# A change to a kernel

A Trainium2 kernel in raw Bass. Each change is traced through the code before it is run; then its result is given, and at the end why.

## The inputs

From the reference program:

~~~python
D_MODEL = 1024
BATCH = 1
SEQ = 512
DEPTH = 2
N_A = DEPTH // 2
N_B = DEPTH - N_A
N_HEADS = 16
HEAD_DIM = D_MODEL // N_HEADS
D_FF = 4 * D_MODEL
CONV_W = 3
Q_BLOCK = 128
N_MOD = 6
EPS = 1e-6
kernel_name = "yoco_shortconv_fox_adaln_trunk"
_drawn_inputs = setup_inputs
def setup_inputs(seed: int = 0) -> dict:
    key = jax.random.key(seed)
    ks = jax.random.split(key, 24)
    D, H, hd, FF = D_MODEL, N_HEADS, HEAD_DIM, D_FF
    nrm = lambda k, shape, s: jax.random.normal(k, shape, jnp.float32) * s
    gain = lambda k, shape: 1.0 + 0.05 * jax.random.normal(k, shape, jnp.float32)
    return {
        "x": nrm(ks[0], (BATCH, SEQ, D), 1.0),
        "c": nrm(ks[1], (BATCH, D), 1.0),
        "ada_w": nrm(ks[2], (DEPTH, D, N_MOD * D), 0.5 * D ** -0.5),
        "ada_b": nrm(ks[3], (DEPTH, N_MOD * D), 0.1),
        "norm_mix_g": gain(ks[4], (DEPTH, D)),
        "norm_mlp_g": gain(ks[5], (DEPTH, D)),
        "sc_w_in": nrm(ks[6], (N_A, D, 3 * D), D ** -0.5),
        "sc_conv": nrm(ks[7], (N_A, CONV_W, D), CONV_W ** -0.5),
        "sc_w_out": nrm(ks[8], (N_A, D, D), D ** -0.5),
        "kv_norm_g": gain(ks[9], (D,)),
        "w_kv": nrm(ks[10], (D, 2 * D), D ** -0.5),
        "k_norm_g": gain(ks[11], (hd,)),
        "w_f": nrm(ks[12], (D, H), 0.5 * D ** -0.5),
        "b_f": jax.random.uniform(ks[13], (H,), jnp.float32, 1.0, 6.0),
        "q_w": nrm(ks[14], (N_B, D, D), D ** -0.5),
        "q_norm_g": gain(ks[15], (N_B, hd)),
        "o_w": nrm(ks[16], (N_B, D, D), D ** -0.5),
        "mlp_w1": nrm(ks[17], (DEPTH, D, FF), D ** -0.5),
        "mlp_w2": nrm(ks[18], (DEPTH, FF, D), FF ** -0.5),
    }
def setup_inputs(seed=0):
    import zlib
    import numpy as np
    out = dict(_drawn_inputs(seed))
    spreads = {}
    factors = {'kv_norm_g': 8.0, 'k_norm_g': 8.0, 'w_f': 8.0, 'q_norm_g': 8.0}
    for name, (base, spread) in spreads.items():
        noise = np.random.default_rng([zlib.crc32(name.encode()), seed]).standard_normal(out[name].shape)
        drawn = base * np.exp(spread * noise) if base else spread * noise
        out[name] = __import__('jax').numpy.asarray(drawn.astype(out[name].dtype))
    for name, factor in factors.items():
        out[name] = (out[name] * factor).astype(out[name].dtype)
    return out
~~~

## The kernel

This version passes the check below. Parts that the changes do not touch are left out, as marked.

~~~python
from contextlib import ExitStack
import concourse.bass as bass
from concourse import mybir
F32 = mybir.dt.float32
F32R = mybir.dt.float32r
BF16 = mybir.dt.bfloat16
ALU = mybir.AluOpType
ACT = mybir.ActivationFunctionType
AX_X = mybir.AxisListType.X
P = 128
D = 1024
T = 512
KT = D // P
TT = T // P
FF = 4 * D
CH = FF // D
HEADS = 16
# ... lines 18 to 22 left out
WIN = 0
WOUT = WIN + 3 * KT
MLP0 = WOUT + KT
KVQ = MLP0 + 2 * CH * KT
OUT = KVQ + 3 * KT
MLP1 = OUT + KT
BLOCKS = MLP1 + 2 * CH * KT
GROUP = 4
# ... lines 31 to 34 left out
KVQ_BANK = {"q": 0, "k": 1, "v": 2}
MISC = 3
R_C, R_MIX, R_MLP, R_CONV, R_KV, R_KN, R_QN = 0, 8, 24, 40, 64, 72, 73
ROWS = 74
# ... lines 39 to 44 left out
def yoco_trunk(nc, x_in, c_in, ada_w, ada_b, norm_mix_g, norm_mlp_g, sc_w_in, sc_conv, sc_w_out,
# ... lines 46 to 71 left out
    h_hi, h_lo = stacked(region_h, [("h_hi", act3, F32R), ("h_lo", act3, F32R)])
    region_g = region(2 * size(act3, F32))
    g_hi, g_lo = stacked(region_g, [("g_hi", act3, F32R), ("g_lo", act3, F32R)])
# ... lines 75 to 85 left out
    o_hi, o_lo = stacked(region_o, [("o_hi", act3, F32R), ("o_lo", act3, F32R)])
# ... lines 87 to 91 left out
    wf_hi, wf_lo, wf_raw, fg_u, fg_l, fg_a, fg_b, fg_p = stacked(region_o, [
# ... lines 93 to 97 left out
    w_hi = new("w_hi", [P, 2, KT, P], F32R)
    w_lo = new("w_lo", [P, 2, KT, P], F32R)
    rms = new("rms", [P, T], F32)
    ssum = new("ssum", [P, T], F32)
    ta = new("ta", [P, 2, T], F32)
    tb = new("tb", [P, 2, T], F32)
    tc = new("tc", [P, 2, T], F32)
    ty = new("ty", [P, 2, T], F32)
    tv = new("tv", [P, T], F32)
    ident = new("ident", [P, P], F32)
    ones = new("ones", [P, P], F32)
# ... lines 109 to 115 left out
    cols = new("cols", [P, ROWS], F32)
    ada_bias = new("ada_bias", [P, 2 * NMOD * KT], F32)
    mod = new("mod", [P, 2 * NMOD * KT], F32)
    gains = new("gains", [P, 4, KT], F32)
# ... lines 120 to 122 left out
    eps_col = new("eps_col", [P, 1], F32)
# ... lines 124 to 128 left out
    def mcol(layer, part, j):
        k = (layer * NMOD + part) * KT
        return mod[:, k + j:k + j + 1] if isinstance(j, int) else mod[:, bass.ds(j + k, 1)]
# ... lines 132 to 135 left out
    with ExitStack() as ctx:
        bank = [ctx.enter_context(nc.psum_tensor(f"bank{i}", [P, T], F32)) for i in range(8)]
        def sem(name):
            return ctx.enter_context(nc.semaphore(name))
        rows_in = sem("rows_in")
        x_loaded = sem("x_loaded")
        wf_loaded = sem("wf_loaded")
# ... lines 143 to 156 left out
        ada_pool = sem("ada_pool")
        ada_turned = sem("ada_turned")
        ada_red = sem("ada_red")
        mod_ok = sem("mod_ok")
# ... lines 161 to 166 stand in the diff
        norm_v = sem("norm_v")
        norm_ok = sem("norm_ok")
        xn_ok = sem("xn_ok")
        hf_ok = sem("hf_ok")
        hh_ok = sem("hh_ok")
        h_ok = sem("h_ok")
        hi_ok = sem("hi_ok")
        lo_ok = sem("lo_ok")
        pe_done = sem("pe_done")
        bank_free = sem("bank_free")
# ... lines 177 to 182 left out
        g_ok = sem("g_ok")
# ... lines 184 to 194 left out
        wf_hi_ok = sem("wf_hi_ok")
        wf_ok = sem("wf_ok")
        wf_zero = sem("wf_zero")
        fg_pe = sem("fg_pe")
# ... lines 199 to 211 left out
        o_hi_ok = sem("o_hi_ok")
        o_ok = sem("o_ok")
        y_turned = sem("y_turned")
        y_ok = sem("y_ok")
# ... lines 216 to 222 stand in the diff
        C_IDENT, C_EPS, C_ONES, C_IDENT_B, C_MASK, C_HEAD, C_PICK, C_NEG_F = 1, 2, 3, 4, 5, 7, 8, 9
        @block.sync
        def _(sp):
            def rows(first, src):
# ... lines 227 to 259 left out
            def mlp(layer, first):
                w1 = mlp_w1[layer].rearrange("(k p) n -> p k n", p=P)
                w2 = mlp_w2[layer].rearrange("(k p) n -> p k n", p=P)
                with sp.Fori(0, CH) as c:
                    pairs(KT * c + first // 2, KT // 2,
                          lambda i: w1[:, :, bass.ds(c * D + i * (2 * P), 2 * P)])
                    pairs(KT * c + (first + KT) // 2, KT // 2,
                          lambda i: w2[:, bass.ds(c * KT, KT), bass.ds(i * (2 * P), 2 * P)])
# ... lines 268 to 274 left out
            for (kind, j), b in BLOCK_OF.items():
                half, slot = b % 2, b // 2 % 2
# ... lines 277 to 291 left out
        def _(pool):
            steps = [0]
            def link(ins):
                steps[0] += 1
                ins.then_inc(pool_step, 1)
                pool.wait_ge(pool_step, steps[0])
# ... lines 298 to 313 left out
            def load(i):
                layer, k, c0, n = todo[i]
# ... lines 316 to 321 left out
            after(pool.affine_select(out=mask_b[:], in_=mask_b[:], compare_op=ALU.is_ge, fill=MASKED,
                                     base=0, pattern=[[-1, P]], channel_multiplier=1), consts)
# ... lines 324 to 328 left out
            for part in range(3):
                one = pool.affine_select(out=pick[:], in_=pick[:], compare_op=ALU.not_equal, fill=1.0,
                                         base=-32 * part, pattern=[[-1, HEADS], [0, P]],
# ... lines 332 to 365 left out
            half = T // 2
# ... lines 367 to 369 left out
            src, dst, shift = fg_a, fg_b, 1
            while shift < T:
                add = pool.tensor_tensor(dst[:, half:], src[:, half:],
                                         src[:, half - shift:half + T - shift], ALU.add)
                link(add)
                src, dst, shift = dst, src, 2 * shift
            f = src[:, half:]
            link(pool.tensor_copy(neg_f[0:HEADS, :], f))
            link(pool.tensor_tensor(fg_u[:], f, neg_f[0:HEADS, :], ALU.subtract))
            link(pool.tensor_copy(neg_f[32:32 + HEADS, :], fg_u[:]))
            link(pool.tensor_copy(fg_p[:], fg_u[:]))
            pool.tensor_tensor(neg_f[64:64 + HEADS, :], fg_u[:], fg_p[:], ALU.subtract).then_inc(fg_ok, 1)
# ... lines 382 to 395 stand in the diff
                    pe.wait_ge(bank_free, 4 * g + jj - 3)
                b, s, out = 4 * g + jj, jj % 2, bank[jj]
                if between:
                    part_of(b, s, out, hi, lo, range(0, 4), ready)
                    between()
                    last = part_of(b, s, out, hi, lo, range(4, KT), ready)
                else:
                    last = part_of(b, s, out, hi, lo, range(KT), ready)
                last.then_inc(pe_done, 1)
            def layer(first, n, hi, lo, ready):
# ... lines 406 to 414 stand in the diff
                        pe.wait_ge(ada_red, n - 3)
                    for i in range(4):
                        c = (ADA_ORDER[n] % ADA_L1) * 4 + i
                        t = turn(bank[4 + n % 4][:, i * P:(i + 1) * P], ada_acc[:, c * P:(c + 1) * P], ident[:])
                    t.then_inc(ada_turned, 1)
# ... lines 420 to 425 left out
            for j in range(KT):
                if j >= 4:
                    pe.wait_ge(x_ok, j - 3)
# ... lines 429 to 435 stand in the diff
            ada_turn(0, ADA_HALF)
            pe.wait_ge(x_ok, KT)
            first_h = lambda k: pe.wait_ge(h_ok, H_MIX0 + k + 1)
            for jj in range(2):
                part_of(jj, jj, bank[jj], h_hi, h_lo, range(0, KT // 2), first_h if jj == 0 else None)
            pe.wait_ge(ada_used, 2 * KT)
            ada_turn(ADA_HALF, ADA_GATE)
            for jj in range(2):
                part_of(jj, jj, bank[jj], h_hi, h_lo, range(KT // 2, KT), first_h if jj == 0 else None).then_inc(pe_done, 1)
            for jj in range(2, GROUP):
                dense(0, jj, h_hi, h_lo)
            layer(1, 3 * KT // GROUP - 1, h_hi, h_lo, None)
            pe.wait_ge(ada_pool, KT)
            ada_turn(ADA_GATE, ADA_MLP)
            for jj in range(GROUP):
# ... lines 451 to 483 stand in the diff
                    if j >= 2:
                        pe.wait_ge(y_ok, j - 1)
                    for t in range(TT):
# ... lines 487 to 500 stand in the diff
                hi, lo = (g_hi, g_lo) if kind == "q" else (h_hi, h_lo)
                last = part_of(b, b % 2, bank[KVQ_BANK[kind]], hi, lo, tiles, ready)
                if tiles[-1] == KT - 1:
                    last.then_inc(pe_done, 1)
# ... lines 505 to 513 left out
            def logits(h):
                hi, lo = q_pad[h % 2]
# ... lines 516 to 540 left out
            def output(h):
# ... lines 542 to 548 left out
                def add(v, kt, t, first=False, end=False):
# ... lines 550 to 552 left out
                for kt in range(1, TT):
                    add(v_hi, kt, pt_hi)
                    add(v_hi, kt, pt_lo)
                    add(v_lo, kt, pt_hi)
                add(v_hi, 0, pt_lo)
# ... lines 558 to 573 stand in the diff
            kvq("q", 0, EARLY, lambda k: pe.wait_ge(h_ok, H_Q + k + 1))
            pe.wait_ge(hn_v, 1)
            v_turn(0)
            kvq("q", 0, LATE, lambda k: pe.wait_ge(h_ok, H_Q + k + 1))
# ... lines 578 to 581 left out
            for i in range(KT):
# ... lines 583 to 605 left out
                if nxt < KT:
                    kvq("v", nxt, range(0, 3))
                turn_probs(2 * i + 1)
                if nxt < KT:
                    kvq("v", nxt, range(3, KT))
# ... lines 611 to 619 stand in the diff
        def _(act):
            steps = [0]
            go = nc.scalar.activation
            def link(ins):
                steps[0] += 1
                ins.then_inc(act_step, 1)
                act.wait_ge(act_step, steps[0])
            def split(g, jj):
                g, jj = g + jj // GROUP, jj % GROUP
                s, pair = jj % 2, jj // 2
                if isinstance(g, int) and 4 * g + jj in BLOCK_OF.values() and s:
                    act.wait_ge(half_in[pair], 16 * (g - KVQ // 4) + 16)
                else:
                    act.wait_ge(raw_in[pair], 16 * g + 16)
                if not isinstance(g, int) or 4 * g + jj >= 2:
                    act.wait_ge(pe_done, 4 * g + jj - 1)
                go(w_hi[:, s, :, :], raw[:, pair, :, s * P:(s + 1) * P], ACT.Copy).then_inc(hi_ok, 1)
            def groups(first, n, step, written_out=False):
                if written_out:
                    for j in range(n * GROUP):
                        step(first + j // GROUP, j % GROUP, j)
                    return
                with act.Fori(0, n) as i:
                    for jj in range(GROUP):
                        step(i + first, jj, 4 * i + jj)
            def square_tile(m, j, s):
# ... lines 646 to 663 stand in the diff
            for j in range(KT):
                act.wait_ge(x_turned, j + 1)
                go(x[:, j, :], bank[j % 4][:], ACT.Copy).then_inc(x_ok, 1)
# ... lines 667 to 673 stand in the diff
                if j % (KT // 2) == 0:
                    act.wait_ge(mod_ok, M_HALF if j == 0 else M_MIX0)
                h_tile(H_MIX0 + j, j, h_hi, gains[:, 0, j:j + 1], mcol(0, 0, j))
            def step_cg(g, jj, j):
                split(g, jj + 2)
                act.wait_ge(pe_done, 4 * g + jj + 1)
                go(z[:, bass.ds(j, 1), CONV - 1:] if not isinstance(j, int) else z[:, j:j + 1, CONV - 1:],
                   bank[jj][:].rearrange("p (a t) -> p a t", a=1), ACT.Copy).then_inc(bank_free, 1)
            def step_xv(g, jj, j):
                split(g, jj + 2)
            def step_bg(g, jj, j):
                act.wait_ge(bank_free, 4 * g + jj - 1)
                z_t = z[:, bass.ds(j, 1), CONV - 1:] if not isinstance(j, int) else z[:, j:j + 1, CONV - 1:]
                go(ta[:, jj % 2, :].rearrange("p (a t) -> p a t", a=1), z_t, ACT.Copy,
                   scale=col(cols, j + (R_CONV + 2 * KT))).then_inc(conv0, 1)
                split(g, jj + 2)
                act.wait_ge(bank_free, 4 * g + jj + 1)
                go(tile3(g_hi, j), tb[:, jj % 2, :], ACT.Copy).then_inc(g_hi_ok, 1)
# ... lines 692 to 710 stand in the diff
                        act.wait_ge(pe_done, 4 * g + jj + 1)
                        act.wait_ge(bank_free, 4 * g + jj)
                        act.wait_ge(g_ok, KT * c + j + (g_base - 1))
                        go(ta[:, jj % 2, :], bank[jj][:], ACT.Relu).then_inc(bank_free, 1)
                        act.wait_ge(bank_free, 4 * g + jj + 1)
                        go(tile3(g_hi, j), ta[:, jj % 2, :], ACT.Square).then_inc(g_hi_ok, 1)
                    return step
                def step_down(g, jj, j):
                    split(g, jj + 2)
                def step_final(g, jj, j):
                    if j < KT - 2:
                        split(g, jj + 2)
                    if j:
                        y_tile(j - 1)
                def y_tile(j):
                    act.wait_ge(y_turned, j + 1)
                    go(y_rows[:, j, :, :], bank[4 + j % 2][:].rearrange("p (t f) -> p t f", f=P),
                       ACT.Copy).then_inc(y_ok, 1)
                g0 = first // GROUP
                with act.Fori(0, CH - 1) as c:
                    groups(4 * c + g0, 2, step_up(c))
                    groups(4 * c + (g0 + 2), 2, step_down)
                c = CH - 1
                groups(4 * c + g0, 2, step_up(c))
                act.wait_ge(g_ok, g_base + KT * CH)
                if final:
# ... lines 737 to 750 stand in the diff
            link(go(fg_l[:], fg_l[:], ACT.Exp, scale=-1.0))
            go(fg_l[:], fg_l[:], ACT.Ln, bias=ones[0:HEADS, 0:1]).then_inc(fg_act, 1)
            def after_block(kind, j):
                b = BLOCK_OF[kind, j] + 2
                split(b // GROUP, b % GROUP)
            def head_square(kind, j):
                act.wait_ge(pe_done, BLOCK_OF[kind, j] + 1)
# ... lines 758 to 788 left out
            def q_high(h):
                half = h % 2
# ... lines 791 to 795 left out
            def exponentials(h):
                for i, qt in enumerate(Q_TILES):
# ... lines 798 to 804 left out
                    go(probs[:, P_OFF[qt]:P_OFF[qt] + n], bank[at_bank][:, c0:c0 + n], ACT.Exp,
                       bias=neg_max[:, s:s + 1], accum_out=p_sum[:, s:s + 1]).then_inc(exp_ok, 1)
            def probs_high(h):
                for i in range(3):
# ... lines 809 to 812 left out
                    go(pt_hi[:, first:first + n, :],
                       bank[4 + i][:, 0:n * P].rearrange("p (b c) -> p b c", c=P),
                       ACT.Copy).then_inc(pt_hi_ok, 1)
            def out_high(h):
# ... lines 817 to 823 stand in the diff
                    h_tile(H_Q + j, j, g_hi, gains[:, 2, j:j + 1], mcol(1, 0, j))
            query_input(0, KT // 2)
            head_square("k", 0)
# ... lines 827 to 838 left out
            for i in range(KT):
# ... lines 840 to 858 left out
                if nxt < KT:
                    k_high(nxt)
                    after_block("k", nxt)
# ... lines 862 to 872 stand in the diff
            tt, stt, ts = nc.vector.tensor_tensor, nc.vector.scalar_tensor_tensor, nc.vector.tensor_scalar
            def link(ins):
                steps[0] += 1
                ins.then_inc(vec_step, 1)
                dve.wait_ge(vec_step, steps[0])
            def split(g, jj):
                g, jj = g + jj // GROUP, jj % GROUP
                s, pair = jj % 2, jj // 2
                dve.wait_ge(hi_ok, 4 * g + jj + 1)
                tt(w_lo[:, s, :, :], raw[:, pair, :, s * P:(s + 1) * P], w_hi[:, s, :, :],
                   ALU.subtract).then_inc(lo_ok, 1)
            def groups(first, n, step, written_out=False, j0=0):
                if written_out:
                    for j in range(n * GROUP):
                        step(first + j // GROUP, j % GROUP, j0 + j)
                    return
                with dve.Fori(0, n) as i:
                    for jj in range(GROUP):
                        step(i + first, jj, 4 * i + jj)
            def add_square(m, s):
                dve.wait_ge(sq_ok, m + 1)
                if not isinstance(m, int) or m:
                    dve.wait_ge(ss_ok, m)
                tt(ssum[:], ssum[:], tb[:, s, :], ALU.add).then_inc(ss_ok, 1)
            def refine_start(dst, y):
                link(stt(out=dst, in0=y, scalar=-0.5, in1=y, op0=ALU.mult, op1=ALU.mult))
# ... lines 899 to 916 stand in the diff
                for j in range(first, last):
# ... lines 918 to 923 stand in the diff
                    dve.wait_ge(ada_turned, n + 1)
                    nc.vector.tensor_reduce(mod[:, 4 * g:4 * g + 4], bank[4 + n % 4][:].rearrange("p (a b) -> p a b", b=P),
                                            AX_X, ALU.add).then_inc(ada_red, 1)
                dve.wait_ge(ada_red, last)
                for n in range(first, last):
                    part = slice(4 * ADA_ORDER[n], 4 * ADA_ORDER[n] + 4)
                    done = tt(mod[:, part], mod[:, part], ada_bias[:, part], ALU.add)
                link(done)
            def gain(n, layer, part, row, tiles=(0, KT)):
                k = (layer * NMOD + part) * KT
                return stt(out=gains[:, n, tiles[0]:tiles[1]], in0=mod[:, k + tiles[0]:k + tiles[1]], scalar=1.0,
                           in1=cols[:, row + tiles[0]:row + tiles[1]], op0=ALU.add, op1=ALU.mult)
# ... lines 936 to 947 left out
            nc.vector.tensor_copy(cols[:], bank[7][:, 0:ROWS]).then_inc(cols_ok, 1)
# ... lines 949 to 954 left out
            tt(c_act[:], cols[:, R_C:R_C + KT], c_tmp[:], ALU.mult).then_inc(c_ok, 1)
            link(ts(q_gain[:], cols[:, R_QN:R_QN + 1], HD ** -0.5, None, ALU.mult))
            link(nc.vector.memset(ssum[:], 0.0))
            dve.wait_ge(c_ok, 1)
# ... lines 959 to 965 stand in the diff
            gain(0, 0, 1, R_MIX, (0, KT // 2)).then_inc(mod_ok, 1)
            split(0, 0)
            make_h(H_MIX0, h_hi, h_lo, 0, KT // 2)
            split(0, 1)
# ... lines 970 to 972 left out
            gain(0, 0, 1, R_MIX, (KT // 2, KT)).then_inc(mod_ok, 1)
# ... lines 974 to 1001 left out
            def step_proj(layer, part, base):
                def step(g, jj, j):
                    split(g, jj + 2)
                    dve.wait_ge(pe_done, 4 * g + jj + 1)
                    dve.wait_ge(bank_free, 4 * g + jj)
                    stt(out=tile3(x, j), in0=bank[jj][:], scalar=mcol(layer, part, j), in1=tile3(x, j),
                        op0=ALU.mult, op1=ALU.add).then_inc(bank_free, 1)
                    if base:
                        add_square(j + base, jj % 2)
# ... lines 1011 to 1024 stand in the diff
                        split(g, jj + 2)
                        dve.wait_ge(bank_free, 4 * g + jj + 1)
                        tt(tb[:, s, :], ta[:, s, :], ta[:, s, :], ALU.mult).then_inc(g_a, 1)
                        dve.wait_ge(g_a, KT * c + j + (g_base - KT + 1))
                        dve.wait_ge(g_hi_ok, KT * c + j + (g_base + 1))
                        tt(tile3(g_lo, j), tb[:, s, :], tile3(g_hi, j), ALU.subtract).then_inc(g_ok, 1)
                    return step
                def step_final(g, jj, j):
                    if j < KT - 2:
                        split(g, jj + 2)
                    dve.wait_ge(pe_done, 4 * g + jj + 1)
                    dve.wait_ge(bank_free, 4 * g + jj)
                    stt(out=x[:, j, :], in0=bank[jj][:], scalar=mcol(layer, 5, j), in1=x[:, j, :],
                        op0=ALU.mult, op1=ALU.add).then_inc(bank_free, 1)
                g0 = first // GROUP
# ... lines 1040 to 1043 left out
                if final:
                    groups(4 * c + g0, 2, step_up(c))
                    groups(4 * c + g0 + 2, 2, step_final, True)
                    return
                ada_reduce(ADA_L1, ADA_L1 + 4)
# ... lines 1049 to 1063 stand in the diff
            def root_of(kind):
                return (tc[:, 0, :], ty[:, 0, :]) if kind == "q" else (tv[:], ty[:, 1, :])
            def head_norm(kind, j):
                v, y = root_of(kind)
# ... lines 1068 to 1083 left out
            def q_low(h):
                own = slice((h % 2) * HD, (h % 2 + 1) * HD)
                hi, lo = q_pad[h % 2]
# ... lines 1087 to 1147 left out
                    after_block("k", nxt)
                    q_low(2 * nxt + 1)
            out_low(HEADS - 1)
            dve.wait_ge(normed, 2 * KT)
# ... lines 1152 to 1161 stand in the diff
    import numpy as np
    import concourse.bacc as bacc
    from concourse.bass_utils import run_bass_kernel_spmd
    nc = bacc.Bacc("TRN2", target_bir_lowering=False, num_devices=1)
# ... lines 1166 to 1174 left out
~~~

## The check

Each version is built for the chip and then run in the instruction-level simulator with its race detector on. The run must end, and the outputs must be finite and agree with the reference within bounds. A version can fail by a data race, a semaphore race, a deadlock, NaN or inf, wrong values, a read of memory that it has not written, or a refusal by the build. The simulator fills memory that was never written with NaN and refuses most reads of bytes that still belong to an earlier tile.

## Change 1, to the kernel above

~~~diff
--- before.py
+++ after.py
@@ -161,6 +161,9 @@
         x_turned = sem("x_turned")
         x_ok = sem("x_ok")
         sq_ok = sem("sq_ok")
+        half_done = sem("half_done")
+        half_ok = sem("half_ok")
+        sq_half = sem("sq_half")
         ss_ok = sem("ss_ok")
         norm_pe = sem("norm_pe")
         norm_y = sem("norm_y")
@@ -216,7 +219,12 @@
         block = ctx.enter_context(nc.Block())
         G_CONV, G_MLP0 = 0, KT
         G_MLP1 = KT + CH * KT
-        H_MIX0, H_MLP0, H_KV, H_Q, H_MLP1 = 0, 8, 16, 24, 32
+        H_MIX0, H_MLP0, H_KV, H_Q, H_MLP1 = 0, KT, 3 * KT, 5 * KT, 6 * KT
+        HALF = [slice(0, T // 2), slice(T // 2, T)]
+        ALL = slice(0, T)
+        SQ = [0, KT, 2 * KT - 1, 3 * KT - 2]
+        def norm_no(n, half):
+            return 2 * n - 1 + half if n else 0
         ADA_ORDER = [0, 2, 1, 3] + list(range(4, 2 * NMOD * KT // 4))
         ADA_HALF, ADA_GATE, ADA_MLP, ADA_GATE2, ADA_L1, ADA_ALL = 2, 4, 6, 10, 12, 24
         M_HALF, M_MIX0, M_MLP0, M_MIX1 = 1, 2, 3, 4
@@ -382,14 +390,16 @@
         @block.tensor
         def _(pe):
             mm, turn = nc.tensor.matmul, nc.tensor.transpose
-            def part_of(b, s, out, hi, lo, tiles, ready=None):
+            def products(out, weights_hi, weights_lo, hi, lo, k, cols=ALL):
+                mm(out[:, cols], weights_hi, hi[:, k, cols], start=(k == 0), stop=False)
+                mm(out[:, cols], weights_hi, lo[:, k, cols], start=False, stop=False)
+                return mm(out[:, cols], weights_lo, hi[:, k, cols], start=False, stop=(k == KT - 1))
+            def part_of(b, s, out, hi, lo, tiles, ready=None, cols=ALL):
                 pe.wait_ge(lo_ok, b + 1)
                 for k in tiles:
                     if ready:
                         ready(k)
-                    mm(out[:], w_hi[:, s, k, :], hi[:, k, :], start=(k == 0), stop=False)
-                    mm(out[:], w_hi[:, s, k, :], lo[:, k, :], start=False, stop=False)
-                    last = mm(out[:], w_lo[:, s, k, :], hi[:, k, :], start=False, stop=(k == KT - 1))
+                    last = products(out, w_hi[:, s, k, :], w_lo[:, s, k, :], hi, lo, k, cols)
                 return last
             def dense(g, jj, hi, lo, ready=None, between=None):
                 if not isinstance(g, int) or g > 0:
@@ -406,9 +416,37 @@
                 with pe.Fori(0, n) as i:
                     for jj in range(GROUP):
                         dense(i + first, jj, hi, lo, ready if jj == 0 else None)
-            def norm_sum(n):
-                pe.wait_ge(ss_ok, KT * (n + 1))
-                mm(bank[4][:], ones[:], ssum[:], start=True, stop=True).then_inc(norm_pe, 1)
+            def norm_sum(n, half):
+                out, cols = bank[4 + half][:, 0:T // 2], HALF[half]
+                pe.wait_ge(ss_ok, SQ[n] + KT - 1)
+                mm(out, ones[:], ssum[:, cols], start=True, stop=False)
+                pe.wait_ge(sq_half, norm_no(n, half))
+                mm(out, ones[:], tb[:, 1, cols], start=False, stop=True).then_inc(norm_pe, 1)
+            def last_block(b, hi, lo, n):
+                pe.wait_ge(bank_free, b - 3)
+                part_of(b, b % 2, bank[3], hi, lo, range(KT), cols=HALF[0]).then_inc(half_done, 1)
+                part_of(b, b % 2, bank[7], hi, lo, range(0, 3), cols=HALF[1])
+                norm_sum(n, 0)
+                part_of(b, b % 2, bank[7], hi, lo, range(3, KT), cols=HALF[1]).then_inc(pe_done, 1)
+                norm_sum(n, 1)
+            def first_pair(base, targets):
+                def step(which, half, k):
+                    out, weights_hi, weights_lo, done = targets[which]
+                    pe.wait_ge(h_ok, base + half * KT + k + 1)
+                    last = products(out, weights_hi(k), weights_lo(k), h_hi, h_lo, k, HALF[half])
+                    if half and k == KT - 1:
+                        last.then_inc(done, 1)
+                for k in range(KT):
+                    step(0, 0, k)
+                    step(1, 0, k)
+                lag = 3
+                for k in range(KT + lag):
+                    if k < KT:
+                        step(0, 1, k)
+                    if k >= lag:
+                        step(1, 1, k - lag)
+            def block_target(b, out):
+                return out, lambda k: w_hi[:, b % 2, k, :], lambda k: w_lo[:, b % 2, k, :], pe_done
             def ada_turn(first, last):
                 for n in range(first, last):
                     if n >= 4:
@@ -429,7 +467,8 @@
                 for t in range(TT):
                     v = turn(bank[j % 4][:, t * P:(t + 1) * P], x_rows[:, t, j * P:(j + 1) * P], ident[:])
                 v.then_inc(x_turned, 1)
-            norm_sum(0)
+            pe.wait_ge(ss_ok, KT)
+            mm(bank[4][:], ones[:], ssum[:], start=True, stop=True).then_inc(norm_pe, 1)
             pe.wait_ge(ada_used, KT)
             pe.wait_ge(norm_v, 1)
             pe.wait_ge(cols_ok, 2)
@@ -451,33 +490,39 @@
                 dense(WOUT // GROUP, jj, g_hi, g_lo, (lambda k: pe.wait_ge(g_ok, G_CONV + k + 1)) if jj == 0 else None)
             pe.wait_ge(ada_pool, 3 * KT)
             ada_turn(ADA_MLP, ADA_GATE2)
-            for jj in range(GROUP):
+            for jj in range(GROUP - 1):
                 dense(WOUT // GROUP + 1, jj, g_hi, g_lo)
+            pe.wait_ge(ada_red, ADA_GATE2)
+            last_block(WOUT + KT - 1, g_hi, g_lo, 1)
+            pe.wait_ge(ada_pool, 4 * KT)
+            pe.wait_ge(bank_free, MLP0)
+            ada_turn(ADA_GATE2, ADA_L1)
             def mlp(first, h_base, g_base, final):
-                def chunk(c, between=None):
-                    g = first // GROUP + 4 * c
-                    layer(g, 2, h_hi, h_lo, lambda k: pe.wait_ge(h_ok, h_base + k + 1))
-                    ready = lambda k: pe.wait_ge(g_ok, g_base + KT * c + k + 1)
-                    if between is None:
-                        layer(g + 2, 2, g_hi, g_lo, ready)
-                        return
-                    for j in range(KT):
-                        dense(g + 2 + j // GROUP, j % GROUP, g_hi, g_lo, ready if j == 0 else None,
-                              between(j - 1) if j else None)
-                with pe.Fori(0, CH - 1) as c:
-                    chunk(c)
-                if final:
-                    chunk(CH - 1, y_turn)
-                    return
-                pe.wait_ge(ada_pool, 7 * KT)
-                ada_turn(ADA_L1, ADA_L1 + 4)
-                g = first // GROUP + 4 * (CH - 1)
-                layer(g, 2, h_hi, h_lo, None)
-                for i in range(2):
-                    ada_turn(ADA_L1 + 4 * (i + 1), ADA_L1 + 4 * (i + 2))
-                    for jj in range(GROUP):
-                        dense(g + 2 + i, jj, g_hi, g_lo,
-                              (lambda k: pe.wait_ge(g_ok, g_base + KT * (CH - 1) + k + 1)) if i + jj == 0 else None)
+                def up(c):
+                    layer(first // GROUP + 4 * c, 2, h_hi, h_lo, None)
+                def down_ready(c):
+                    return lambda k: pe.wait_ge(g_ok, g_base + KT * c + k + 1)
+                g = first // GROUP
+                pe.wait_ge(bank_free, first)
+                pe.wait_ge(lo_ok, first + 2)
+                first_pair(h_base, [block_target(first + i, bank[i]) for i in range(2)])
+                for jj in range(2, 2 * GROUP):
+                    dense(g + jj // GROUP, jj % GROUP, h_hi, h_lo)
+                layer(g + 2, 2, g_hi, g_lo, down_ready(0))
+                with pe.Fori(1, CH - 1) as c:
+                    up(c)
+                    layer(4 * c + (g + 2), 2, g_hi, g_lo, down_ready(c))
+                if not final:
+                    pe.wait_ge(ada_pool, 7 * KT)
+                    ada_turn(ADA_L1, ADA_L1 + 4)
+                up(CH - 1)
+                ready = down_ready(CH - 1)
+                for j in range(KT if final else KT - 1):
+                    if not final and j % GROUP == 0:
+                        at_group = ADA_L1 + 4 * (j // GROUP + 1)
+                        ada_turn(at_group, at_group + 4)
+                    dense(g + 4 * (CH - 1) + 2 + j // GROUP, j % GROUP, g_hi, g_lo, ready if j == 0 else None,
+                          y_turn(j - 1) if final and j else None)
             def y_turn(j):
                 def go():
                     pe.wait_ge(bank_free, BLOCKS - KT + j + 1)
@@ -487,14 +532,9 @@
                         v = turn(bank[4 + j % 2][:, t * P:(t + 1) * P], x[:, j, t * P:(t + 1) * P], ident[:])
                     v.then_inc(y_turned, 1)
                 return go
-            pe.wait_ge(ada_red, ADA_GATE2)
-            norm_sum(1)
-            pe.wait_ge(norm_v, 2)
-            pe.wait_ge(ada_pool, 4 * KT)
-            ada_turn(ADA_GATE2, ADA_L1)
             mlp(MLP0, H_MLP0, G_MLP0, False)
             pe.wait_ge(ada_red, ADA_ALL)
-            norm_sum(2)
+            last_block(KVQ - 1, g_hi, g_lo, 2)
             EARLY, LATE = range(0, KT // 2), range(KT // 2, KT)
             def kvq(kind, j, tiles, ready=None):
                 b = BLOCK_OF[kind, j]
@@ -558,16 +598,11 @@
                 last = add(v_lo, 0, pt_hi, end=True)
                 last.then_inc(pv_ok, 1)
             pe.wait_ge(consts, C_NEG_F)
-            pe.wait_ge(norm_v, 3)
             pe.wait_ge(wf_ok, 1)
-            for k in range(KT):
-                pe.wait_ge(h_ok, H_KV + k + 1)
-                mm(bank[7][:], wf_hi[:, k, :], h_hi[:, k, :], start=(k == 0), stop=False)
-                mm(bank[7][:], wf_hi[:, k, :], h_lo[:, k, :], start=False, stop=False)
-                f = mm(bank[7][:], wf_lo[:, k, :], h_hi[:, k, :], start=False, stop=(k == KT - 1))
-            f.then_inc(fg_pe, 1)
+            pe.wait_ge(lo_ok, KVQ + 1)
             pe.wait_ge(bank_free, KVQ)
-            kvq("k", 0, range(KT))
+            first_pair(H_KV, [(bank[7], lambda k: wf_hi[:, k, :], lambda k: wf_lo[:, k, :], fg_pe),
+                              block_target(KVQ, bank[KVQ_BANK["k"]])])
             kvq("v", 0, EARLY)
             head_sum("k", 0)
             kvq("v", 0, LATE)
@@ -611,9 +646,10 @@
             output(HEADS - 1)
             pe.wait_ge(bank_free, OUT)
             pe.wait_ge(v_ok, KT)
-            layer(OUT // GROUP, 2, o_hi, o_lo, lambda k: pe.wait_ge(o_ok, 2 * k + 2))
-            norm_sum(3)
-            pe.wait_ge(norm_v, 4)
+            for j in range(KT - 1):
+                dense(OUT // GROUP + j // GROUP, j % GROUP, o_hi, o_lo,
+                      (lambda k: pe.wait_ge(o_ok, 2 * k + 2)) if j == 0 else None)
+            last_block(OUT + KT - 1, o_hi, o_lo, 3)
             mlp(MLP1, H_MLP1, G_MLP1, True)
             y_turn(KT - 1)()
         @block.scalar
@@ -646,18 +682,35 @@
                 if not isinstance(m, int) or m >= 2:
                     act.wait_ge(ss_ok, m - 1)
                 go(tb[:, s, :], tile3(x, j), ACT.Square).then_inc(sq_ok, 1)
-            def norm_root(n):
-                act.wait_ge(norm_pe, n + 1)
-                link(go(ty[:, 0, :], bank[4][:], ACT.Ln, bias=eps_col[:], scale=1.0 / D))
-                go(ty[:, 0, :], ty[:, 0, :], ACT.Exp, scale=-0.5).then_inc(norm_y, 1)
-                go(tc[:, 0, :], bank[4][:], ACT.Identity, bias=eps_col[:], scale=1.0 / D).then_inc(norm_v, 1)
-            def h_tile(m, j, hi, gain, shift):
+            def norm_root(n, half, cols):
+                act.wait_ge(norm_pe, norm_no(n, half) + 1)
+                sums = bank[4 + half][:, 0:cols.stop - cols.start]
+                link(go(ty[:, 0, cols], sums, ACT.Ln, bias=eps_col[:], scale=1.0 / D))
+                go(ty[:, 0, cols], ty[:, 0, cols], ACT.Exp, scale=-0.5).then_inc(norm_y, 1)
+                go(tc[:, 0, cols], sums, ACT.Identity, bias=eps_col[:], scale=1.0 / D).then_inc(norm_v, 1)
+            def h_tile(m, j, hi, gain, shift, cols=ALL):
                 act.wait_ge(xn_ok, m + 1)
                 if m >= 2:
                     act.wait_ge(h_ok, m - 1)
-                go(ta[:, j % 2, :], tc[:, j % 2, :], ACT.Identity, bias=shift, scale=gain).then_inc(hf_ok, 1)
+                go(ta[:, j % 2, cols], tc[:, j % 2, cols], ACT.Identity, bias=shift, scale=gain).then_inc(hf_ok, 1)
                 act.wait_ge(hf_ok, m + 1)
-                go(hi[:, j, :], ta[:, j % 2, :], ACT.Copy).then_inc(hh_ok, 1)
+                go(hi[:, j, cols], ta[:, j % 2, cols], ACT.Copy).then_inc(hh_ok, 1)
+            def last_square(n, half, b):
+                if half == 0:
+                    act.wait_ge(half_ok, n)
+                    act.wait_ge(ss_ok, SQ[n] + KT - 2)
+                else:
+                    act.wait_ge(bank_free, b + 1)
+                go(tb[:, 1, HALF[half]], x[:, KT - 1, HALF[half]], ACT.Square).then_inc(sq_half, 1)
+            def norm_in_halves(n, b, base, gain, shift):
+                last_square(n, 0, b)
+                norm_root(n, 0, HALF[0])
+                last_square(n, 1, b)
+                for m in range(2 * KT):
+                    if m == 2:
+                        norm_root(n, 1, HALF[1])
+                    j = m % KT
+                    h_tile(base + m, j, h_hi, gain(j), shift(j), HALF[m // KT])
             nc.scalar.preload_act_table_set("natural_log_exp_and_others")
             act.wait_ge(cols_ok, 1)
             go(c_tmp[:], cols[:, R_C:R_C + KT], ACT.Exp, scale=-1.0).then_inc(silu_e, 1)
@@ -667,7 +720,7 @@
                 act.wait_ge(x_ok, j + 1)
                 square_tile(j, j, j % 2)
             act.wait_ge(consts, C_EPS)
-            norm_root(0)
+            norm_root(0, 0, ALL)
             for jj in range(2):
                 split(0, jj)
             for j in range(KT):
@@ -692,19 +745,25 @@
             groups(WIN // GROUP, 2, step_cg)
             groups(WIN // GROUP + 2, 2, step_xv)
             groups(WIN // GROUP + 4, 2, step_bg)
-            def step_proj(base):
+            def step_proj(base=None):
                 def step(g, jj, j):
                     split(g, jj + 2)
                     act.wait_ge(bank_free, 4 * g + jj + 1)
                     square_tile(j + base, j, jj % 2)
                 return step
             act.wait_ge(g_ok, G_CONV + KT)
-            groups(WOUT // GROUP, 2, step_proj(KT))
-            norm_root(1)
+            def into_stream(first, n):
+                for j in range(KT - 1):
+                    step_proj(SQ[n])(first // GROUP + j // GROUP, j % GROUP, j)
+                if n == 2:
+                    act.wait_ge(wf_loaded, 16)
+                    act.wait_ge(wf_zero, 2)
+                    go(wf_hi[:, :, 0:HEADS], wf_raw[:], ACT.Copy).then_inc(wf_hi_ok, 1)
+                split((first + KT + 1) // GROUP, (first + KT + 1) % GROUP)
+            into_stream(WOUT, 1)
             act.wait_ge(mod_ok, M_MLP0)
-            for j in range(KT):
-                h_tile(H_MLP0 + j, j, h_hi, gains[:, 1, j:j + 1], mcol(0, 3, j))
-            def mlp(first, g_base, ss_base, final):
+            norm_in_halves(1, WOUT + KT - 1, H_MLP0, lambda j: gains[:, 1, j:j + 1], lambda j: mcol(0, 3, j))
+            def mlp(first, g_base, final):
                 def step_up(c):
                     def step(g, jj, j):
                         split(g, jj + 2)
@@ -737,14 +796,9 @@
                     groups(4 * c + g0 + 2, 2, step_final, True)
                     y_tile(KT - 1)
                 else:
-                    groups(4 * c + g0 + 2, 2, step_proj(ss_base), True)
-            mlp(MLP0, G_MLP0, 2 * KT, False)
-            act.wait_ge(wf_loaded, 16)
-            act.wait_ge(wf_zero, 2)
-            go(wf_hi[:, :, 0:HEADS], wf_raw[:], ACT.Copy).then_inc(wf_hi_ok, 1)
-            norm_root(2)
-            for j in range(KT):
-                h_tile(H_KV + j, j, h_hi, cols[:, R_KV + j:R_KV + j + 1], 0.0)
+                    into_stream(first + (2 * CH - 1) * KT, 2)
+            mlp(MLP0, G_MLP0, False)
+            norm_in_halves(2, KVQ - 1, H_KV, lambda j: cols[:, R_KV + j:R_KV + j + 1], lambda j: 0.0)
             act.wait_ge(fg_pe, 1)
             go(fg_u[:], bank[7][0:HEADS, :], ACT.Identity, bias=bf_col[:]).then_inc(fg_act, 1)
             link(go(fg_l[:], bank[7][0:HEADS, :], ACT.Abs, bias=bf_col[:]))
@@ -817,7 +871,7 @@
                 own = slice((h % 2) * HD, (h % 2 + 1) * HD)
                 act.wait_ge(pv_ok, h + 1)
                 go(o_hi[own, h // 2, :], bank[7][own, :], ACT.Copy).then_inc(o_hi_ok, 1)
-            act.wait_ge(ss_ok, 3 * KT)
+            act.wait_ge(norm_pe, norm_no(2, 1) + 1)
             act.wait_ge(mod_ok, M_MIX1)
             def query_input(first, last):
                 for j in range(first, last):
@@ -862,11 +916,9 @@
                     q_high(2 * nxt + 1)
                     v_copy(nxt)
             out_high(HEADS - 1)
-            groups(OUT // GROUP, 2, step_proj(3 * KT))
-            norm_root(3)
-            for j in range(KT):
-                h_tile(H_MLP1 + j, j, h_hi, gains[:, 3, j:j + 1], mcol(1, 3, j))
-            mlp(MLP1, G_MLP1, 4 * KT, True)
+            into_stream(OUT, 3)
+            norm_in_halves(3, OUT + KT - 1, H_MLP1, lambda j: gains[:, 3, j:j + 1], lambda j: mcol(1, 3, j))
+            mlp(MLP1, G_MLP1, True)
         @block.vector
         def _(dve):
             steps = [0]
@@ -899,18 +951,18 @@
             def refine_end(dst, v, y):
                 link(tt(dst, dst, v, ALU.mult))
                 link(stt(out=dst, in0=dst, scalar=1.5, in1=y, op0=ALU.add, op1=ALU.mult))
-            def norm_end(n):
-                dve.wait_ge(norm_y, n + 1)
-                refine_start(rms[:], ty[:, 0, :])
-                dve.wait_ge(norm_v, n + 1)
-                refine_end(rms[:], tc[:, 0, :], ty[:, 0, :])
-            def xn(m, j):
+            def norm_end(n, half, cols):
+                dve.wait_ge(norm_y, norm_no(n, half) + 1)
+                refine_start(rms[:, cols], ty[:, 0, cols])
+                dve.wait_ge(norm_v, norm_no(n, half) + 1)
+                refine_end(rms[:, cols], tc[:, 0, cols], ty[:, 0, cols])
+            def xn(m, j, cols=ALL):
                 if m >= 2:
                     dve.wait_ge(hh_ok, m - 1)
-                tt(tc[:, j % 2, :], x[:, j, :], rms[:], ALU.mult).then_inc(xn_ok, 1)
-            def h_low(m, j, hi, lo):
+                tt(tc[:, j % 2, cols], x[:, j, cols], rms[:, cols], ALU.mult).then_inc(xn_ok, 1)
+            def h_low(m, j, hi, lo, cols=ALL):
                 dve.wait_ge(hh_ok, m + 1)
-                tt(lo[:, j, :], ta[:, j % 2, :], hi[:, j, :], ALU.subtract).then_inc(h_ok, 1)
+                tt(lo[:, j, cols], ta[:, j % 2, cols], hi[:, j, cols], ALU.subtract).then_inc(h_ok, 1)
             def make_h(base, hi, lo, first=0, last=KT):
                 xn(base + first, first)
                 xn(base + first + 1, first + 1)
@@ -918,6 +970,29 @@
                     h_low(base + j, j, hi, lo)
                     if j + 2 < last:
                         xn(base + j + 2, j + 2)
+            def last_tile(half, b, layer, part):
+                cols = HALF[half]
+                if half == 0:
+                    dve.wait_ge(half_done, half_count[0] + 1)
+                    half_count[0] += 1
+                else:
+                    dve.wait_ge(pe_done, b + 1)
+                    dve.wait_ge(bank_free, b)
+                stt(out=x[:, KT - 1, cols], in0=bank[7 if half else 3][:, cols], scalar=mcol(layer, part, KT - 1),
+                    in1=x[:, KT - 1, cols], op0=ALU.mult, op1=ALU.add).then_inc(bank_free if half else half_ok, 1)
+            def norm_in_halves(n, b, base, layer, part):
+                last_tile(0, b, layer, part)
+                norm_end(n, 0, HALF[0])
+                last_tile(1, b, layer, part)
+                for m in range(2):
+                    xn(base + m, m, HALF[0])
+                for m in range(2 * KT):
+                    h_low(base + m, m % KT, h_hi, h_lo, HALF[m // KT])
+                    if m == 1:
+                        norm_end(n, 1, HALF[1])
+                    if m + 2 < 2 * KT:
+                        xn(base + m + 2, (m + 2) % KT, HALF[(m + 2) // KT])
+            half_count = [0]
             def ada_reduce(first, last):
                 for n in range(first, last):
                     g = ADA_ORDER[n]
@@ -959,7 +1034,7 @@
             for j in range(KT):
                 add_square(j, j % 2)
                 ada_first_step(0, j)
-            norm_end(0)
+            norm_end(0, 0, ALL)
             dve.wait_ge(x_turned, KT)
             link(nc.vector.memset(z[:, :, 0:CONV - 1], 0.0))
             ada_reduce(0, ADA_HALF)
@@ -1011,14 +1086,22 @@
                 return step
             ada_reduce(ADA_GATE, ADA_MLP)
             link(nc.vector.memset(ssum[:], 0.0))
-            groups(WOUT // GROUP, 1, step_proj(0, 2, KT), True)
-            ada_reduce(ADA_MLP, ADA_GATE2)
-            gain(1, 0, 4, R_MLP).then_inc(mod_ok, 1)
-            groups(WOUT // GROUP + 1, 1, step_proj(0, 2, KT), True, GROUP)
-            norm_end(1)
-            make_h(H_MLP0, h_hi, h_lo)
+            def into_stream(first, n, layer, part, before_second_group=None):
+                for j in range(KT - 1):
+                    if j == GROUP and before_second_group:
+                        before_second_group()
+                    step_proj(layer, part, SQ[n])(first // GROUP + j // GROUP, j % GROUP, j)
+                if n == 2:
+                    dve.wait_ge(wf_hi_ok, 1)
+                    tt(wf_lo[:, :, 0:HEADS], wf_raw[:], wf_hi[:, :, 0:HEADS], ALU.subtract).then_inc(wf_ok, 1)
+                split((first + KT + 1) // GROUP, (first + KT + 1) % GROUP)
+            def mlp_gain():
+                ada_reduce(ADA_MLP, ADA_GATE2)
+                gain(1, 0, 4, R_MLP).then_inc(mod_ok, 1)
+            into_stream(WOUT, 1, 0, 2, mlp_gain)
+            norm_in_halves(1, WOUT + KT - 1, H_MLP0, 0, 2)
             ada_reduce(ADA_GATE2, ADA_L1)
-            def mlp(layer, first, g_base, ss_base, final):
+            def mlp(layer, first, g_base, final):
                 def step_up(c):
                     def step(g, jj, j):
                         s = jj % 2
@@ -1049,15 +1132,13 @@
                 gain(2, 1, 1, R_MIX + KT).then_inc(mod_ok, 1)
                 link(nc.vector.memset(ssum[:], 0.0))
                 groups(4 * c + g0, 2, step_up(c))
-                for i in range(2):
-                    ada_reduce(ADA_L1 + 4 * (i + 1), ADA_L1 + 4 * (i + 2))
-                    groups(4 * c + g0 + 2 + i, 1, step_proj(layer, 5, ss_base), True, GROUP * i)
-                link(gain(3, 1, 4, R_MLP + KT))
-            mlp(0, MLP0, G_MLP0, 2 * KT, False)
-            dve.wait_ge(wf_hi_ok, 1)
-            tt(wf_lo[:, :, 0:HEADS], wf_raw[:], wf_hi[:, :, 0:HEADS], ALU.subtract).then_inc(wf_ok, 1)
-            norm_end(2)
-            make_h(H_KV, h_hi, h_lo)
+                ada_reduce(ADA_L1 + 4, ADA_L1 + 8)
+                def rest():
+                    ada_reduce(ADA_L1 + 8, ADA_ALL)
+                    link(gain(3, 1, 4, R_MLP + KT))
+                into_stream(first + (2 * CH - 1) * KT, 2, layer, 5, rest)
+            mlp(0, MLP0, G_MLP0, False)
+            norm_in_halves(2, KVQ - 1, H_KV, 0, 5)
             def after_block(kind, j):
                 b = BLOCK_OF[kind, j] + 2
                 split(b // GROUP, b % GROUP)
@@ -1152,10 +1233,9 @@
             dve.wait_ge(v_copied, KT)
             nc.vector.memset(ssum[:], 0.0).then_inc(bank_free, OUT - KVQ)
             dve.wait_ge(bank_free, OUT)
-            groups(OUT // GROUP, 2, step_proj(1, 2, 3 * KT))
-            norm_end(3)
-            make_h(H_MLP1, h_hi, h_lo)
-            mlp(1, MLP1, G_MLP1, 4 * KT, True)
+            into_stream(OUT, 3, 1, 2)
+            norm_in_halves(3, OUT + KT - 1, H_MLP1, 1, 2)
+            mlp(1, MLP1, G_MLP1, True)
 _INS = ["x", "c", "ada_w", "ada_b", "norm_mix_g", "norm_mlp_g", "sc_w_in", "sc_conv", "sc_w_out",
         "kv_norm_g", "w_kv", "k_norm_g", "w_f", "b_f", "q_w", "q_norm_g", "o_w", "mlp_w1", "mlp_w2"]
 def kernel(**inputs):
~~~

### Trace

1. Hunks in order.
 - Semaphores: adds `half_done`, `half_ok`, `sq_half`.
 - Constants: new `H_*` bases, `HALF`, `ALL`, `SQ = [0, 8, 15, 22]`, and `norm_no`.
 - PE helpers: `products`, and `part_of` with a column range.
 - PE norms: `norm_sum(n, half)` on banks 4 and 5 (256 columns each), reading `ssum` and `tb[:, 1]`. `last_block` uses banks 3 and 7. `first_pair` and `block_target` are new.
 - PE norm 0: an explicit matmul into bank 4.
 - PE WOUT: three dense blocks, a wait on `ada_red`, then `last_block`, then the ada turns. `mlp` is restructured.
 - PE forget gate and block KVQ: interleaved by `first_pair`. OUT ends in `last_block`.
 - ACT: `norm_root` and `h_tile` take columns. `last_square`, `norm_in_halves` and `into_stream` are new, and the wf copy moves into `into_stream`. The wait before `query_input` becomes one on `norm_pe`.
 - DVE: column arguments on `norm_end`, `xn` and `h_low`. `last_tile`, `norm_in_halves` and `into_stream` are new.

2. Block numbers. KT = 8, WIN = 0, WOUT = 24, MLP0 = 24 + 8 = 32. With CH = 4, KVQ = 32 + 64 = 96. The WOUT blocks are 24 to 31, and block b uses weight slot b % 2.

3. Norm 0. PE waits `ss_ok` 8 and writes all of bank 4, incrementing `norm_pe` to 1. ACT `norm_root(0, 0, ALL)` waits `norm_no(0, 0) + 1` = 1 and reads `bank[4][:, 0:512]`. DVE waits `norm_y` 1 and `norm_v` 1. This agrees with the former counts.

4. Square counts. `step_proj(SQ[1])` runs for j = 0..6 with m = 8..14, so `ss_ok` reaches 15. `norm_sum(1, 0)` waits `SQ[1] + KT - 1` = 15. For n = 2 the squares are m = 15..21 and the wait is 22. For n = 3 they are 22..28 and the wait is 29. The three agree.

5. Is `tb[:, 1]` free for the last square? Tile 5 used slot 1, with m = SQ + 5. `last_square` waits `ss_ok` at SQ + 6, and that count includes m = SQ + 5. The slot is free by `act.wait_ge(ss_ok, SQ[n] + KT - 2)`.

6. Banks at `last_block(31, ...)`. The wait `bank_free` 28 covers block 27, the last user of bank 3. Ada groups 6 to 9 use banks 6, 7, 4 and 5, and `pe.wait_ge(ada_red, ADA_GATE2)` waits for 10 reductions, so banks 7, 4 and 5 have been read. Can PE wait here for something DVE owes later? DVE performs those reductions in `mlp_gain` before j = 4, and the turns they need are issued before block 28. That wait is met.

7. Accumulation bits. The Trainium skill's page on PSUM says that a first matmul clears the whole bank's bits over the written quadrants and leaves the data. In `first_pair` the second half starts only after all eight k of the first half, so the cleared bits belong to a finished sum. In `last_block` the halves sit in banks 3 and 7, and the norm sum placed inside the second half goes to bank 4. No open sum is disturbed.

8. Count of `pe_done` on PE up to `last_block(31)`. Blocks 0 and 1 give one each, blocks 2 and 3 are dense, `layer(1, 5, ...)` gives blocks 4 to 23, WOUT group 0 gives 24 to 27, and the loop over `GROUP - 1` gives 28 to 30. The total is 31. In `last_block`, the first `part_of` increments `half_done`, not `pe_done`. The second runs k = 0..2 into bank 7 with no increment. Then comes `norm_sum(n, 0)`. Only after it does `part_of(..., range(3, KT), cols=HALF[1]).then_inc(pe_done, 1)` make `pe_done` 32.

9. What does `norm_sum(1, 0)` need? It needs `ss_ok` 15, then `pe.wait_ge(sq_half, norm_no(n, half))` with norm_no(1, 0) = 2 - 1 + 0 = 1. The only increment of `sq_half` printed is the end of `last_square` on ACT. For n = 1 it is first reached through `norm_in_halves(1, ...)`, which follows `into_stream(WOUT, 1)`.

10. ACT in `into_stream(24, 1)`. Trip j = 0 has g = 6, jj = 0: `split(g, 2)` is block 26. Trip j = 3 is block 29. The last trip, j = 6, has g = 7, jj = 2: `split(7, 4)` becomes g = 8, jj = 0, block 32, and waits `pe_done` 31, which blocks 0 to 30 supply. It then waits `bank_free` 31 and squares tile 6. After the loop comes `split((first + KT + 1) // GROUP, (first + KT + 1) % GROUP)` with 24 + 8 + 1 = 33, so `split(8, 1)`.

11. Does `split(8, 1)` wait for block 31? Its guard is `act.wait_ge(pe_done, 4 * g + jj - 1)` = 32 + 1 - 1 = 32. Block 33 overwrites `w_hi[:, 1]`, which block 31 reads, so this guard is the slot protection. It requires the very increment that stands at the end of `last_block(31)`.

12. Closing the cycle. PE stands at `sq_half` ≥ 1 with `pe_done` = 31. ACT stands at `pe_done` ≥ 32 and has not issued `last_square(1, 0)`. DVE, after j = 6, reaches its own `split(8, 1)` and waits `hi_ok` 34, which ACT gives only after its guard. DVE therefore never reaches `last_tile(0)`, so `half_ok` stays 0 too. Could another increment of `pe_done` help? The later ones come from PE blocks after `last_block`, on the same blocked queue. Could PE overtake? The skill's tensor-engine page allows only weight loads to be pulled ahead, while matmuls stay in program order, and the wait belongs to PE's stream before the matmuls of k = 3..7.

13. Is ACT's split of 33 perhaps one block too high as counted? The passing code ran j = 7 as `split(7, 5)`, which is also block 33, and also waited for 32. There PE's block 31 waited for nothing from ACT after that split. The change adds the `sq_half` dependence in the middle of block 31 while keeping the split ahead of the square. The cycle is real.

14. Can something fail earlier? Before block 31, norm 0 and the first `make_h` run with full columns and unchanged counts. The partial bank 7 products read `g_hi` and `g_lo`, already waited for at WOUT, and weights under `lo_ok` 32. DVE's split of block 31 came at j = 5, so that wait passes. The first bank 4 matmul reads `ssum` after `ss_ok` 15. No unordered access shows before the stall.

15. Remaining places. `into_stream` has the same order at MLP0's last down layer (guard 96 for block 97, needed before `sq_half` 3) and at OUT, so each would stall alike. The `norm_no` waits, 1 to 6 on `sq_half` and 2 to 7 on `norm_pe`, agree with their increments.

16. Ranking. One fault is certain on every schedule: at block 31 PE waits for ACT's half square, ACT waits in the split of block 33 for block 31's `pe_done`, and DVE waits for ACT. The forecast is that the run stops in norm 1 with three engines blocked.

Verdict before the run: it deadlocks (chance of passing: 2 in 100).

### Result

The version deadlocked.

~~~text
DeadlockException: Deadlock detected!
simulate(): machine quiescent with 47 timeline(s) still parked — deadlock:
  core 0 I-10361: parked on SemWait { wait: SyncWait { sync_type: semaphore, id: 147, ant_name: Some("lo_ok"), wait_mode: sem_ge_reg, wait_value: None, wait_reg: Some("SP_tmp_268") }, receive_overhead_ns: 0 }
  core 0 I-1609: parked on SemWait { wait: SyncWait { sync_type: semaphore, id: 136, ant_name: Some("sq_half"), wait_mode: sem_ge_imm, wait_value: Some(1), wait_reg: None }, receive_overhead_ns: 29 }
~~~

## Trying a fix

Steps 9 to 12 found this fault: PE's wait is the message's `sq_half` 1, while ACT's split of block 33 needs `pe_done` 32. The repair must issue `last_square(n, 0, b)` before that split, and DVE's `last_tile(0, ...)` before its counterpart, for all three calls.

~~~diff
--- before.py
+++ after.py
@@ -707,4 +707,5 @@
                 norm_root(n, 0, HALF[0])
                 last_square(n, 1, b)
+                split((b + 2) // GROUP, (b + 2) % GROUP)
                 for m in range(2 * KT):
                     if m == 2:
@@ -760,5 +761,4 @@
                     act.wait_ge(wf_zero, 2)
                     go(wf_hi[:, :, 0:HEADS], wf_raw[:], ACT.Copy).then_inc(wf_hi_ok, 1)
-                split((first + KT + 1) // GROUP, (first + KT + 1) % GROUP)
             into_stream(WOUT, 1)
             act.wait_ge(mod_ok, M_MLP0)
@@ -987,4 +987,5 @@
                 for m in range(2):
                     xn(base + m, m, HALF[0])
+                split((b + 2) // GROUP, (b + 2) % GROUP)
                 for m in range(2 * KT):
                     h_low(base + m, m % KT, h_hi, h_lo, HALF[m // KT])
@@ -1095,5 +1096,4 @@
                     dve.wait_ge(wf_hi_ok, 1)
                     tt(wf_lo[:, :, 0:HEADS], wf_raw[:], wf_hi[:, :, 0:HEADS], ALU.subtract).then_inc(wf_ok, 1)
-                split((first + KT + 1) // GROUP, (first + KT + 1) % GROUP)
             def mlp_gain():
                 ada_reduce(ADA_MLP, ADA_GATE2)
~~~

ACT now gives `sq_half` before it needs `pe_done` b + 1, so PE can finish its block. DVE frees bank 7 before it waits for `hi_ok`, and ACT's second square waits only for that. Block b + 2 is 33, 97 and MLP1 + 1, so each split still happens once and in order, ahead of the next block's. The risk is a fault in the later norms or `first_pair` that the deadlock hid; the printed counts agree. Chance of passing: 83 in 100.

The patched version passed the check.

The run confirms the predicted cycle's cure and shows no later fault behind it in norms 1 to 3; the patched version was not run on a chip. The patch cures the fault. It gives up only an early place in the queues: the split of block b + 2 now stands ahead of the first `h_tile` and `h_low`. ACT's split could also stand right after `norm_root(n, 0, HALF[0])`. No run tested that place, nor the ACT or DVE hunks alone.

## Why change 1 failed

The rule comes from the code: a wait is never met if every increment that could meet it stands, in an in-order queue, behind another wait that in turn needs an increment queued behind the first wait, directly or through further engines. Before the change, the last `step_proj` made the same split, but block 31 had no inner wait on ACT, so its matmuls ran to their increment. A chip would hang too (not run), since the matmuls stay in program order by the tensor-engine skill page.

The trace in hindsight. The forecast was right, by the real cause. Steps 9 to 12 decided it, and they hold. Step 16 is false in "with three engines blocked": the message also shows an SP wait on `lo_ok` parked, so at least four. The result settles the stall at the first `sq_half` wait, and that nothing failed before it. Step 15's later stalls were not run in the failing version; the patched version has neither, since both `into_stream` splits have moved. Step 6 takes `bank_free` as one count per block, partly on left-out DVE lines. SP's loading lines are left out too, so its dependence is likely rather than traced.

To carry over. When a wait on another engine is placed inside a block before its completion increment, check that the other engine's queue holds nothing ahead of its answering increment that needs that block's completion, such as a prefetch into the block's weight slot.
